# A change to a kernel

A Trainium2 kernel in Tile. Each change is traced through the code before it is run; then its result is given, and at the end why.

## The reference

~~~python
import jax, jax.numpy as jnp
from jax import lax
import numpy as np
D_MODEL = 1024
BATCH = 1
SEQ = 2048
DEPTH = 1
CHUNK = 64
Q_BLOCK = 128
N_HEADS = 8
D_LATENT = D_MODEL // 8
V_HEAD_DIM = 64
ATTN_WIDTH = N_HEADS * V_HEAD_DIM
IDX_HEADS = 8
IDX_DIM = 64
TOPK_MAX = 256
POOL_WINDOWS = (2, 4, 8, 16)
N_POOL_GROUPS = 4
POOL_WIDTH = D_MODEL // 2
POOL_GROUP = POOL_WIDTH // N_POOL_GROUPS
ROPE_THETA = 500000.0
ROPE_FRACTION = 4
D_FF = 11 * D_MODEL // 4
CONV_WIDTH = 3
LN_EPS = 1e-5
ALPHA = (2.0 * DEPTH) ** 0.25
BETA = (8.0 * DEPTH) ** -0.25
PROJ_SIZES = (N_HEADS * D_LATENT,
              D_LATENT,
              IDX_HEADS * IDX_DIM,
              IDX_HEADS,
              IDX_DIM,
              POOL_WIDTH,
              2 * D_MODEL)
PROJ_WIDTH = sum(PROJ_SIZES)
PROJ_SPLITS = tuple(int(v) for v in np.cumsum(PROJ_SIZES)[:-1])
kernel_name = "hybrid_sparse_pool_convffn_deepnorm"
def layer_norm(x, g, b):
    xf = x.astype(jnp.float32)
    mu = jnp.mean(xf, axis=-1, keepdims=True)
    var = jnp.mean(jnp.square(xf - mu), axis=-1, keepdims=True)
    return ((xf - mu) * lax.rsqrt(var + LN_EPS)).astype(x.dtype) * g + b
def rope_cos_sin(positions, dim):
    half = dim // ROPE_FRACTION // 2
    inv_freq = ROPE_THETA ** (-jnp.arange(half, dtype=jnp.float32) / half)
    ang = positions.astype(jnp.float32)[..., None] * inv_freq
    return jnp.cos(ang), jnp.sin(ang)
def apply_partial_rope(x, cos, sin):
    half = cos.shape[-1]
    r = 2 * half
    if x.ndim == 4:
        cos, sin = cos[:, :, None, :], sin[:, :, None, :]
    cos, sin = cos.astype(x.dtype), sin.astype(x.dtype)
    x1, x2 = x[..., :half], x[..., half:r]
    return jnp.concatenate([x1 * cos - x2 * sin, x2 * cos + x1 * sin, x[..., r:]], axis=-1)
def sparse_indexed_attention(q, k_lat, v_lat, q_idx, w_idx, k_idx):
    B, S, H, DL = q.shape
    topk = min(TOPK_MAX, S // 4)
    n_blocks = S // Q_BLOCK
    key_chunk = jnp.arange(S) // CHUNK
    attn_scale = DL ** -0.5
    idx_scale = IDX_DIM ** -0.5
    head_w_scale = IDX_HEADS ** -0.5
    gather = jax.vmap(lambda table, ids: table[ids])
    def one_block(blk):
        start = blk * Q_BLOCK
        qb = lax.dynamic_slice_in_dim(q, start, Q_BLOCK, axis=1)
        qib = lax.dynamic_slice_in_dim(q_idx, start, Q_BLOCK, axis=1)
        wib = lax.dynamic_slice_in_dim(w_idx, start, Q_BLOCK, axis=1)
        q_chunk = (start + jnp.arange(Q_BLOCK)) // CHUNK
        admissible = key_chunk[None, :] <= q_chunk[:, None]
        rel = jax.nn.relu(jnp.einsum('bqhd,bsd->bqhs', qib, k_idx).astype(jnp.float32) * idx_scale)
        idx_score = jnp.einsum('bqh,bqhs->bqs', wib.astype(jnp.float32) * head_w_scale, rel)
        idx_score = jnp.where(admissible[None], idx_score, -jnp.inf)
        _, sel = lax.top_k(idx_score, topk)
        valid = (sel // CHUNK) <= q_chunk[None, :, None]
        k_sel = gather(k_lat, sel)
        v_sel = gather(v_lat, sel)
        s = jnp.einsum('bqhd,bqkd->bqhk', qb, k_sel).astype(jnp.float32) * attn_scale
        s = jnp.where(valid[:, :, None, :], s, -jnp.inf)
        p = jax.nn.softmax(s, axis=-1).astype(v_sel.dtype)
        return jnp.einsum('bqhk,bqkd->bqhd', p, v_sel)
    out = lax.map(one_block, jnp.arange(n_blocks))
    return jnp.transpose(out, (1, 0, 2, 3, 4)).reshape(B, S, H, DL)
def multiscale_pool(u, w_pool, pool_scale):
    B, S, _ = u.shape
    cs = jnp.cumsum(u.astype(jnp.float32), axis=1)
    t = jnp.arange(S)
    means = []
    for g, w in enumerate(POOL_WINDOWS):
        csg = cs[..., g * POOL_GROUP:(g + 1) * POOL_GROUP]
        lagged = jnp.pad(csg, ((0, 0), (w, 0), (0, 0)))[:, :S]
        count = jnp.minimum(t + 1, w).astype(jnp.float32)[None, :, None]
        means.append((csg - lagged) / count)
    pooled = jnp.concatenate(means, axis=-1).astype(u.dtype) - u
    grouped = pooled.reshape(B, S, N_POOL_GROUPS, POOL_GROUP)
    mixed = jnp.einsum('bsgc,gcd->bsgd', grouped, w_pool).reshape(B, S, POOL_WIDTH)
    return mixed * pool_scale
def conv_ffn(x, conv_w, conv_b, w_up, w_down):
    h = x @ w_up
    h = lax.conv_general_dilated(h, conv_w[:, None, :], window_strides=(1,),
                                 padding=[(CONV_WIDTH - 1, 0)],
                                 dimension_numbers=('NWC', 'WIO', 'NWC'),
                                 feature_group_count=2 * D_FF) + conv_b
    gate, val = jnp.split(h, 2, axis=-1)
    return (jax.nn.silu(gate) * val) @ w_down
def setup_inputs(seed: int = 0) -> dict:
    key = jax.random.key(seed)
    ks = jax.random.split(key, 18)
    def nrm(k, shape, scale):
        return jax.random.normal(k, shape, jnp.float32) * scale
    x = nrm(ks[0], (BATCH, SEQ, D_MODEL), 1.0)
    offsets = jax.random.randint(ks[1], (BATCH, 1), 0, 4096, dtype=jnp.int32)
    positions = (offsets + jnp.arange(SEQ, dtype=jnp.int32)[None, :]).astype(jnp.int32)
    return {
        "x": x,
        "positions": positions,
        "w_in": nrm(ks[2], (DEPTH, D_MODEL, PROJ_WIDTH), D_MODEL ** -0.5),
        "w_uv": nrm(ks[3], (DEPTH, N_HEADS, D_LATENT, V_HEAD_DIM), D_LATENT ** -0.5),
        "w_attn_branch": nrm(ks[4], (DEPTH, ATTN_WIDTH, D_MODEL), ATTN_WIDTH ** -0.5),
        "w_pool": nrm(ks[5], (DEPTH, N_POOL_GROUPS, POOL_GROUP, POOL_GROUP), POOL_GROUP ** -0.5),
        "pool_scale": 1.0 + nrm(ks[6], (DEPTH, POOL_WIDTH), 0.1),
        "w_pool_branch": nrm(ks[7], (DEPTH, POOL_WIDTH, D_MODEL), POOL_WIDTH ** -0.5),
        "w_out": nrm(ks[8], (DEPTH, D_MODEL, D_MODEL), BETA * D_MODEL ** -0.5),
        "ln1_g": 1.0 + nrm(ks[9], (DEPTH, D_MODEL), 0.02),
        "ln1_b": nrm(ks[10], (DEPTH, D_MODEL), 0.02),
        "conv_w": nrm(ks[11], (DEPTH, CONV_WIDTH, 2 * D_FF), CONV_WIDTH ** -0.5),
        "conv_b": nrm(ks[12], (DEPTH, 2 * D_FF), 0.01),
        "w_ffn_up": nrm(ks[13], (DEPTH, D_MODEL, 2 * D_FF), D_MODEL ** -0.5),
        "w_ffn_down": nrm(ks[14], (DEPTH, D_FF, D_MODEL), BETA * D_FF ** -0.5),
        "ln2_g": 1.0 + nrm(ks[15], (DEPTH, D_MODEL), 0.02),
        "ln2_b": nrm(ks[16], (DEPTH, D_MODEL), 0.02),
    }
def reference(x, positions, w_in, w_uv, w_attn_branch, w_pool, pool_scale, w_pool_branch,
              w_out, ln1_g, ln1_b, conv_w, conv_b, w_ffn_up, w_ffn_down, ln2_g, ln2_b):
    B, S, _ = x.shape
    cos_q, sin_q = rope_cos_sin(positions, D_LATENT)
    cos_i, sin_i = rope_cos_sin(positions, IDX_DIM)
    for l in range(DEPTH):
        proj = x @ w_in[l]
        q, c_kv, q_idx, w_idx, k_idx, pool_in, gate_logits = jnp.split(proj, PROJ_SPLITS, axis=-1)
        q = apply_partial_rope(q.reshape(B, S, N_HEADS, D_LATENT), cos_q, sin_q)
        k_lat = apply_partial_rope(c_kv, cos_q, sin_q)
        q_idx = apply_partial_rope(q_idx.reshape(B, S, IDX_HEADS, IDX_DIM), cos_i, sin_i)
        k_idx = apply_partial_rope(k_idx, cos_i, sin_i)
        attn = sparse_indexed_attention(q, k_lat, c_kv, q_idx, w_idx, k_idx)
        attn = jnp.einsum('bshd,hde->bshe', attn, w_uv[l]).reshape(B, S, ATTN_WIDTH)
        branch_a = attn @ w_attn_branch[l]
        branch_b = multiscale_pool(pool_in, w_pool[l], pool_scale[l]) @ w_pool_branch[l]
        gate_a, gate_b = jnp.split(jax.nn.sigmoid(gate_logits), 2, axis=-1)
        mixed = (gate_a * branch_a + gate_b * branch_b) @ w_out[l]
        x = layer_norm(ALPHA * x + mixed, ln1_g[l], ln1_b[l])
        ffn = conv_ffn(x, conv_w[l], conv_b[l], w_ffn_up[l], w_ffn_down[l])
        x = layer_norm(ALPHA * x + ffn, ln2_g[l], ln2_b[l])
    return x
_drawn_inputs = setup_inputs
def setup_inputs(seed=0):
    import zlib
    import numpy as np
    out = dict(_drawn_inputs(seed))
    spreads = {}
    factors = {'ln1_g': 2.723, 'ln1_b': 2.801, 'conv_b': 8.0, 'ln2_g': 2.865, 'ln2_b': 2.858}
    for name, (base, spread) in spreads.items():
        noise = np.random.default_rng([zlib.crc32(name.encode()), seed]).standard_normal(out[name].shape)
        drawn = base * np.exp(spread * noise) if base else spread * noise
        out[name] = __import__('jax').numpy.asarray(drawn.astype(out[name].dtype))
    for name, factor in factors.items():
        out[name] = (out[name] * factor).astype(out[name].dtype)
    return out
~~~

## The kernel

This version passes the check below. Parts that the changes do not touch are left out, as marked.

~~~python
import math
from contextlib import ExitStack
import concourse.bass as bass
import concourse.tile as tile
from concourse import mybir
from concourse.masks import make_identity
from concourse._compat import with_exitstack
F32 = mybir.dt.float32
F32R = mybir.dt.float32r
BF16 = mybir.dt.bfloat16
F16 = mybir.dt.float16
I32 = mybir.dt.int32
AF = mybir.ActivationFunctionType
OP = mybir.AluOpType
PSUM = bass.MemoryType.PSUM
S, D = 2048, 1024
P = 128
NB = S // P
G = 512
NG = S // G
RB = G // P
DC = D // P
H, DL, VD = 8, 128, 64
IH, ID = 8, 64
TOPK = 256
PW = 512
WINDOWS = (2, 4, 8, 16)
HALO = 16
DFF = 2816
NF = DFF // P
EPS = 1e-5
ALPHA = 2.0 ** 0.25
C_Q, C_KV, C_IDX, C_POOL, C_GA, C_GB = 0, 1024, 1024, 1736, 2248, 3272
W_IDX = 712
ROT = 16
FREQS = [500000.0 ** (-i / ROT) for i in range(ROT)]
TWO_PI = (6.28125, 0.0019350051879882812, 3.019813448190689e-07, 1.0253376273028358e-11)
MAGIC = 12582912.0
PI32 = 3.1415925
NEG = -3e38
MASKED = -1e30
ULP = 0.6 * 2.0 ** -23
SCALE = DL ** -0.5
SPLIT = (0, 256, 448, 448, 640, 768, 896, 1024)
LAG = 2
LEAD = 2.5
SLACK = 3.0
NPRE = 2
OFF = (4,)
PB = 0
FW = ()
DG = 2
DQ = 0
MS = 'vector'
FIN = 1
GROUPS = ((0, 1), (2,), (3,))
P1AT = (2, 2)
P1N = 1
NFIRST = 1
FINE = "fine"
PAUSE = "pause"
GRAIN = 1
RATE = 0.75
CAP = 1.5
EARLY = 2
SWITCH = "A--"
NSH = (12, 4)
TAIL = ("DPP", "A--", "APV", "D--", "A--", "D--", "A--", "D--")
SCAN = 1.04
def drain(gen):
    for _ in gen:
        pass
class Clocks:
    def __init__(self):
        self.pe = self.dve = self.act = self.pool = 0.0
        self.work = {"dve": 0.0, "act": 0.0, "pool": 0.0}
    def slowest(self):
        return max(self.dve, self.act)
    def backlog(self):
        return self.slowest() - self.pe
class Paced:
    def __init__(self, engine, which, clocks):
        self._e, self._w, self._c = engine, which, clocks
    def __getattr__(self, name):
        f = getattr(self._e, name)
        if not callable(f) or name == "dma_start":
            return f
        def call(*args, **kw):
# ... lines 89 to 112 left out
    def __init__(self, nc, clocks):
        self.tensor = Paced(nc.tensor, "pe", clocks)
        self.vector = Paced(nc.vector, "dve", clocks)
        self.scalar = Paced(nc.scalar, "act", clocks)
        self.gpsimd = Paced(nc.gpsimd, "pool", clocks)
        self.sync = nc.sync
class Share:
    def __init__(self, gen, steps, of):
        self.gen, self.rate, self.credit, self.done = gen, steps / of, 0.0, False
    def tick(self):
        self.credit += self.rate
        while self.credit > 0 and not self.done:
            self.credit -= 1
            self.step()
    def step(self):
        try:
            next(self.gen)
        except StopIteration:
            self.done = True
    def flush(self):
        while not self.done:
            self.step()
class Weights:
    def __init__(self, k, specs, pool=True, first=False):
        self.k, self.specs, self.pool, self.first = k, specs, pool, first
        self.raw, self.parts, self.off = {}, {}, ()
    def load(self, i):
        if i < len(self.specs) and i not in self.raw:
            tiles = []
            for ap in self.specs[i]:
                t = self.k.raw(list(ap.shape))
                self.k.nc.sync.dma_start(t, ap)
                tiles.append(t)
            self.raw[i] = tiles
    def load_one(self, i, n):
        ap = self.specs[i][n]
        t = self.k.raw(list(ap.shape))
        self.k.nc.sync.dma_start(t, ap)
        return t
    def split(self, i, pool=None):
        pool = self.pool and i not in self.off if pool is None else pool
        if i < len(self.specs) and i not in self.parts:
            self.load(i)
            self.parts[i] = [self.k.split_new(t, pool=pool or self.first and (i, n) != (0, 0))
                             for n, t in enumerate(self.raw[i])]
            self.raw[i] = None
    def get(self, i, ahead=2):
        self.split(i)
        for j in range(1, ahead + 1):
            self.load(i + j)
        self.split(i + 1)
        return self.parts.pop(i)
class Kern:
    def __init__(self, ctx, tc, a, out):
# ... lines 167 to 169 left out
        self.const = ctx.enter_context(tc.tile_pool(name="const", bufs=1))
        self.big = ctx.enter_context(tc.tile_pool(name="big", bufs=42))
        self.mid = ctx.enter_context(tc.tile_pool(name="mid", bufs=8))
        self.sm = ctx.enter_context(tc.tile_pool(name="sm", bufs=4))
        self.p1 = ctx.enter_context(tc.tile_pool(name="p1", bufs=4, space=PSUM))
        self.p2 = ctx.enter_context(tc.tile_pool(name="p2", bufs=2, space=PSUM))
        self.dram = ctx.enter_context(tc.tile_pool(name="dram", bufs=1, space=bass.MemoryType.DRAM))
        self.n = 0
        self.credit = self.seen = 0.0
    def _name(self, s):
        self.n += 1
        return f"{s}{self.n}"
    def T(self, shape, dt=F32):
        return self.big.tile(shape, dt, tag="s4", name=self._name("b"))
    def raw(self, shape):
        return self.T(shape)
    def M(self, shape, dt=F32):
        return self.mid.tile(shape, dt, tag="s2", name=self._name("m"))
    def C(self, shape, dt=F32, name="c"):
        n = self._name(name)
        return self.const.tile(shape, dt, tag=n, name=n)
    def sml(self, shape, dt=F32, tag="t", bufs=None):
        return self.sm.tile(shape, dt, tag=tag, name=self._name(tag), bufs=bufs)
    def PS1(self, shape=(P, 512)):
        return self.p1.tile(list(shape), F32, tag="p1", name=self._name("p1_"))
    def PS2(self, shape=(P, 1024)):
        return self.p2.tile(list(shape), F32, tag="p2", name=self._name("p2_"))
    def DT(self, shape, dt=F32, name="d"):
        n = self._name(name)
        return self.dram.tile(shape, dt, tag=n, name=n)
    def split(self, hi, lo, src, pool=False):
        nc = self.nc
        if pool:
            nc.gpsimd.tensor_scalar(hi, src, 1.0, 1.0, op0=OP.mult, op1=OP.mult)
            nc.gpsimd.tensor_tensor(lo, src, hi.bitcast(F32), op=OP.subtract)
        else:
            nc.scalar.activation(hi, src, AF.Copy)
            nc.vector.tensor_tensor(lo, src, hi.bitcast(F32), op=OP.subtract)
    def split_new(self, src, pool=False):
        hi, lo = self.T(list(src.shape), F32R), self.T(list(src.shape), F32R)
        self.split(hi, lo, src, pool)
        return hi, lo
    def mm3(self, ps, ah, al, bh, bl, first, last):
        mm = self.nc.tensor.matmul
        mm(ps, ah, bh, start=first, stop=False)
        mm(ps, ah, bl, start=False, stop=False)
        mm(ps, al, bh, start=False, stop=last)
    def store(self, dst, src):
        self.stores.append((dst, src))
    def after(self, n, f):
        if n == 0:
            f()
        else:
            self.late.append([n, f])
    def flush(self):
        while self.late:
            self.late.pop(0)[1]()
# ... lines 227 to 249 left out
    def run_to_end(self, gen):
        for step in gen:
            self.turn(step)
    def settle(self):
        for _ in range(2):
            for dst, src in self.older:
                self.nc.sync.dma_start(dst, src)
            self.older, self.stores = self.stores, []
    def tables(self):
        nc = self.nc
        posf = self.M([NB, P])
        nc.vector.tensor_copy(posf, self.posi)
        inv = self.C([P, ROT], name="inv")
        for i, f in enumerate(FREQS):
            nc.gpsimd.memset(inv[:, i:i + 1], f)
        pp = self.PS1()
        nc.tensor.transpose(pp[:, :NB], posf, self.ident[:NB, :NB])
        pos = self.C([P, NB], name="pos")
        nc.vector.tensor_copy(pos, pp[:, :NB])
        self.cos = self.C([P, NB, ROT], name="cos")
        self.sin = self.C([P, NB, ROT], name="sin")
        n = NB * ROT
        ang = self.M([P, NB, ROT])
        nc.vector.tensor_tensor(ang, pos.unsqueeze(2).to_broadcast([P, NB, ROT]),
                                inv[:, None, :].to_broadcast([P, NB, ROT]), op=OP.mult)
        ang = ang.rearrange("p b r -> p (b r)")
        kf = self.M([P, n])
        for s in (2.0 ** 21, 2.0 ** 10, 1.0):
            nc.vector.tensor_scalar(kf, ang, 1.0 / (2 * math.pi * s), MAGIC, op0=OP.mult, op1=OP.add)
            nc.vector.tensor_scalar(kf, kf, MAGIC, None, op0=OP.subtract)
            for c in TWO_PI:
                nc.vector.scalar_tensor_tensor(ang, kf, -c * s, ang, op0=OP.mult, op1=OP.add)
        for tab, shift in ((self.sin, 0.0), (self.cos, math.pi / 2)):
            r = self.M([P, n])
            nc.vector.tensor_scalar(r, ang, shift, None, op0=OP.add)
            nc.vector.tensor_scalar(kf, r, PI32, -2 * math.pi, op0=OP.is_gt, op1=OP.mult)
            nc.vector.tensor_tensor(r, r, kf, op=OP.add)
            nc.vector.tensor_scalar(r, r, PI32, -PI32, op0=OP.min, op1=OP.max)
            nc.scalar.activation(tab.rearrange("p b r -> p (b r)"), r, AF.Sin)
        sc = self.M([4, P])
        nc.sync.dma_start(sc, self.a["pool_scale"].rearrange("o (g p) -> (o g) p", p=P))
        nc.tensor.transpose(pp[:, 16:20], sc, self.ident[:4, :4])
        nc.vector.tensor_copy(self.pscale, pp[:, 16:20])
        wp = self.T([P, 4, P])
        nc.sync.dma_start(wp, self.a["w_pool"][0].rearrange("g c d -> c g d"))
        self.wpool = self.C([P, 2, 4, P], F32R, name="wpool")
        self.split(self.wpool[:, 0], self.wpool[:, 1], wp)
    def setup(self):
        nc = self.nc
        self.ident = self.C([P, P], name="ident")
        make_identity(self.tc.nc, self.ident)
        self.mhalf = self.C([P, 1], name="mhalf")
        nc.gpsimd.memset(self.mhalf, -0.5)
        self.ws = self.C([P, NB, IH], name="ws")
        self.kst = self.C([P, S], F32R, name="kst")
        self.halo = self.C([P, 4, HALO], name="halo")
        nc.gpsimd.memset(self.halo, 0.0)
        self.rcount = self.C([P, HALO], name="rcount")
        for t in range(HALO):
            nc.gpsimd.memset(self.rcount[:, t:t + 1], 1.0 / (t + 1))
        self.pscale = self.C([P, 4], name="pscale")
        self.d_cv = [self.DT([G, DL], name="cv") for _ in range(NG)]
        self.d_xT = [[self.DT([P, 2, 2, G], name="xT") for _ in range(DC // 2)] for _ in range(NG)]
        self.d_qi = [self.DT([P, IH * ID], name="qi") for _ in range(NB)]
        self.d_kT = [self.DT([P, G], name="kT") for _ in range(NG)]
        self.d_q = [self.DT([P, H, G], name="q") for _ in range(NG)]
        self.d_gm = [self.DT([P, DC, 2, G], name="gm") for _ in range(NG)]
        self.d_msk = [self.DT([P, P * (b + 1)], BF16, name="msk") for b in range(NB)]
        self.d_at = [self.DT([P, 4, G], name="at") for _ in range(NG)]
        self.d_x1 = [self.DT([P, D], name="x1") for _ in range(NB)]
        self.I = {}
        w = self.a["w_in"][0]
        def cols(c0, n):
            v = w[:, c0:c0 + n].rearrange("(k p) c -> p k c", p=P)
            return [v[:, 0:4], v[:, 4:8]]
        wpb = self.a["w_pool_branch"][0].rearrange("(k p) c -> p k c", p=P)
        specs = []
        self.wi = Weights(self, [cols(C_IDX, 256), cols(C_IDX + 256, 256), cols(C_IDX + 512, 200)], pool=False,
                          first=True)
        for g in range(NG):
            specs += [cols(C_POOL + 256 * c, 256) for c in range(2)]
            specs += [cols(C_Q + 256 * c, 256) for c in range(4)]
            specs += [cols(C_GA + 256 * j, 256) for j in range(4)]
            for j in range(4):
                specs += [cols(C_GB + 256 * j, 256), [wpb[:, :, 256 * j:256 * j + 256]]]
        self.ab = Weights(self, specs)
        self.nab = len(specs) // NG
    def load_x(self, g, parts=1):
        self.xr[g] = [self.T([P, D]) for _ in range(RB)]
        self.load_x_part(g, 0, D // parts)
    def load_x_part(self, g, c0, c1):
        for rb, t in enumerate(self.xr[g]):
            self.nc.sync.dma_start(t[:, c0:c1], self.a["x"][0, (g * RB + rb) * P:(g * RB + rb + 1) * P, c0:c1])
    def transpose_rows(self, rows, out, banks=2):
        for c in range(DC // 2):
            if banks == 1:
                hi, lo = self.T([P, 2, G], F32R), self.T([P, 2, G], F32R)
                for i in range(2):
                    ps = self.PS1()
                    for rb in range(RB):
                        d0 = (2 * c + i) * P
                        self.nc.tensor.transpose(ps[:, rb * P:(rb + 1) * P], rows[rb][:, d0:d0 + P], self.ident)
                    self.split(hi[:, i], lo[:, i], ps)
                out.append((hi, lo))
# ... lines 354 to 356 left out
            for i in range(2):
                for rb in range(RB):
                    d0 = (2 * c + i) * P
                    self.nc.tensor.transpose(ps[:, i, rb * P:(rb + 1) * P], rows[rb][:, d0:d0 + P], self.ident)
            out.append(self.split_new(ps))
            yield 0.9
    def pre_transpose(self, g, pairs):
        out = []
        gen = self.transpose_rows(self.xr.pop(g), out)
        for _ in range(pairs):
            next(gen)
        self.early = (out, gen, pairs)
    def transpose_ahead(self, g, use):
        if self.early is None:
            self.pre_transpose(g, 1)
        (self.xt, gen, n), self.early = self.early, None
        for c in range(DC // 2):
            if c + 1 >= n:
                next(gen, None)
            use(c)
            for i, t in enumerate(self.xt[c]):
                self.store(self.d_xT[g][c][:, i], t.bitcast(F32))
            yield
    def load_parts(self, g, pairs):
        for c in pairs:
            parts = self.T([P, 2, G], F32R), self.T([P, 2, G], F32R)
            for i, t in enumerate(parts):
                self.nc.sync.dma_start(t.bitcast(F32), self.d_xT[g][c][:, i])
            self.xr.setdefault(g, []).append(parts)
    def proj_t(self, ps, w, c0, pairs=range(DC // 2)):
        for dc in (2 * c + i for c in pairs for i in range(2)):
            xh, xl = self.xt[dc // 2]
            wh, wl = w[dc // 4]
            i, j = dc % 2, dc % 4
            self.mm3(ps, wh[:, j, c0:c0 + P], wl[:, j, c0:c0 + P], xh[:, i], xl[:, i], dc == 0, dc == DC - 1)
            if i and dc + 1 < DC and (dc // 2) % GRAIN == GRAIN - 1:
                yield FINE
    def proj_r(self, ps, w, rb, n, pairs=range(DC // 2)):
        r = slice(rb * P, (rb + 1) * P)
        for dc in (2 * c + i for c in pairs for i in range(2)):
            xh, xl = self.xt[dc // 2]
            wh, wl = w[dc // 4]
            i, j = dc % 2, dc % 4
            self.mm3(ps, xh[:, i, r], xl[:, i, r], wh[:, j, :n], wl[:, j, :n], dc == 0, dc == DC - 1)
            if i and dc + 1 < DC and (dc // 2) % GRAIN == GRAIN - 1:
                yield FINE
# ... lines 403 to 421 left out
    def proj_index(self, g, done):
        nc = self.nc
        rows = [self.T([P, 704]) for _ in range(RB)]
        self.rows[g] = rows
        for c in range(3):
            if g == 0:
                self.wi_parts.append(self.wi.get(c))
            w = self.wi_parts[c]
            n = 256 if c < 2 else 200
            if c == 0:
                accs = [self.PS1() for _ in range(RB)]
                def use(pair):
                    for rb in range(RB):
                        drain(self.proj_r(accs[rb][:, :256], w, rb, 256, [pair]))
                yield from self.transpose_ahead(g, use)
                if g + 1 < NG:
                    self.load_x(g + 1)
                else:
                    self.ab.split(0)
                    self.load_parts(0, range(NFIRST))
            for rb in range(RB):
                if c == 0:
                    ps = accs[rb]
                else:
                    if (c, rb) == P1AT and g + 1 < NG:
                        self.pre_transpose(g + 1, P1N)
                    ps = self.PS1()
                    yield from self.proj_r(ps[:, :n], w, rb, n)
                b = g * RB + rb
                if c < 2:
                    nc.scalar.activation(rows[rb][:, c * 256:(c + 1) * 256], ps[:, :256], AF.Copy)
                else:
                    nc.scalar.activation(rows[rb][:, 512:640], ps[:, :128], AF.Copy)
                    nc.scalar.activation(rows[rb][:, 640:704], ps[:, 136:200], AF.Copy)
                    nc.scalar.activation(self.ws[:, b], ps[:, 128:136], AF.Copy, scale=IH ** -0.5)
                yield 2.6
            if c == 0 and g == 0:
                self.tables()
            if c == 1 and done:
                done()
    def finish_index(self, g):
        nc = self.nc
        rows = self.rows.pop(g)
        krs, kds = self.M([P, RB, DL]), self.M([P, RB, 2, ID])
        for rb in range(RB):
            b = g * RB + rb
            r = rows[rb]
            self.store(self.d_cv[g][rb * P:(rb + 1) * P, :], r[:, :DL])
            kr = krs[:, rb]
            self.rope((kr[:, 0:16], kr[:, 16:32]), (r[:, 0:16], r[:, 16:32]),
                      self.cos[:, b], self.sin[:, b], [P, ROT])
            nc.scalar.activation(kr[:, 32:], r[:, 32:DL], AF.Copy)
            v = r[:, 128:704].rearrange("p (h d) -> p h d", d=ID)
            cb = self.cos[:, b, ::2][:, None, :].to_broadcast([P, 9, 8])
            sb = self.sin[:, b, ::2][:, None, :].to_broadcast([P, 9, 8])
            self.rope((v[:, :, 0:8], v[:, :, 8:16]), (v[:, :, 0:8], v[:, :, 8:16]), cb, sb, [P, 9, 8])
            self.store(self.d_qi[b], r[:, 128:640])
            kd = kds[:, rb]
            nc.vector.tensor_copy(kd, r[:, 640:704][:, None, :].to_broadcast([P, 2, ID]))
        def transposes():
            self.keys(g, krs, kds)
        return transposes
    def keys(self, g, krs, kds):
# ... lines 485 to 487 left out
        for rb in range(RB):
            nc.tensor.transpose(pk[:, rb * P:(rb + 1) * P], krs[:, rb], self.ident)
            nc.tensor.transpose(pi[:, rb * P:(rb + 1) * P], kds[:, rb].rearrange("p a d -> p (a d)"), self.ident)
        kT = self.M([P, G])
        nc.scalar.activation(kT, pk, AF.Copy)
# ... lines 493 to 522 left out
    def store_q(self):
        g, c, rows = self.qpend.pop(0)
        for i in range(2):
            ps = self.PS1()
            for rb in range(RB):
                self.nc.tensor.transpose(ps[:, rb * P:(rb + 1) * P], rows[:, rb, i * DL:(i + 1) * DL], self.ident)
            t = self.M([P, G])
            self.nc.scalar.activation(t, ps, AF.Copy)
            self.nc.scalar.dma_start(self.d_q[g][:, 2 * c + i], t)
# ... lines 532 to 560 left out
        def first():
            nc.gpsimd.tensor_copy(self.halo[:, k], u[:, G:])
            add()
        def add():
            cur, s = st["cur"], st["s"]
            nxt = self.T([P, HALO + G])
            lo = HALO - (win - 2 * s)
            nc.gpsimd.tensor_tensor(nxt[:, lo:], cur[:, lo:], cur[:, lo - s:HALO + G - s], op=OP.add)
            st["cur"], st["s"] = nxt, 2 * s
        def last():
            add() if k else first()
            self.fins.append([FIN, less])
        def less():
            cur = st["cur"]
            p = self.M([P, G])
            nc.vector.scalar_tensor_tensor(p, cur[:, HALO:], 1.0 / win, u[:, HALO:], op0=OP.mult, op1=OP.subtract)
            if g == 0:
                t = self.sml([P, HALO], tag="head")
                nc.gpsimd.tensor_tensor(t[:, :win], cur[:, HALO:HALO + win], self.rcount[:, :win], op=OP.mult)
                nc.gpsimd.tensor_tensor(p[:, :win], t[:, :win], u[:, HALO:HALO + win], op=OP.subtract)
            t = self.T([P, 2, G], F32R)
            self.split(t[:, 0], t[:, 1], p)
            self.pooled.append(t)
        return [first] * (k > 0) + [add] * (k - 1) + [last]
    def lazy_step(self):
        for f in self.fins:
            f[0] -= 1
        if self.fins and self.fins[0][0] <= 0:
            self.fins.pop(0)[1]()
        if self.lazy:
            self.lazy.pop(0)()
# ... lines 592 to 604 left out
    def proj_gates(self, g):
# ... lines 606 to 618 left out
                def gate(dst=self.d_gm[g][:, 2 * j + i, 0], ps=ps):
                    ga = self.M([P, G])
                    nc.scalar.activation(ga, ps, AF.Sigmoid)
                    nc.scalar.dma_start(dst, ga)
                self.after(DG, gate)
                yield 5.2
        for j in range(4):
# ... lines 626 to 636 left out
            for i in range(2):
                ps = self.PS1()
                yield from self.proj_t(ps, w, i * P)
                def gate(ps=ps):
                    gb = self.M([P, G])
                    nc.scalar.activation(gb, ps, AF.Sigmoid)
                    gates.append(gb)
                self.after(DG, gate)
                yield 5.2
            if j == 3 and g + 1 < NG:
                self.load_parts(g + 1, range(NPRE, DC // 2))
            if j == 3 and g + 1 == NG:
                self.scores_to(1)
            (wh, wl), = self.ab.get(base + 5 + 2 * j)
            for i in range(2):
# ... lines 652 to 659 left out
                nc.vector.tensor_tensor(gates[i], ps, gates[i], op=OP.mult)
                self.store(self.d_gm[g][:, 2 * j + i, 1], gates[i])
                if j == 3 and g + 1 == NG:
                    self.scores_to(2 * i + 2)
                yield 2.6
    def index_scores(self, g):
# ... lines 666 to 668 left out
        def load(b):
            rows[b] = self.M([P, IH * ID])
            nc.sync.dma_start(rows[b], self.d_qi[b])
        def double(b):
            qd = doubled[b] = self.T([P, IH, 2, ID])
            nc.vector.tensor_copy(qd, rows.pop(b).rearrange("p (h d) -> p h d", d=ID)[:, :, None, :]
                                  .to_broadcast([P, IH, 2, ID]))
        def prepare(b):
            qd = doubled.pop(b)
            ps = self.PS2([P, IH, P])
            for h in range(IH):
                nc.tensor.transpose(ps[:, h], qd[:, h].rearrange("p a d -> p (a d)"), self.ident)
            parts[b] = self.split_new(ps)
        load(blocks[0])
        yield PAUSE
        double(blocks[0])
        yield PAUSE
        prepare(blocks[0])
        yield PAUSE
        for b in blocks:
            N = P * (b + 1)
            more = b + 1 in blocks
            if more:
                load(b + 1)
            qh, ql = parts.pop(b)
            if N <= 1024:
                spans = [(0, N)]
            else:
                spans = [(0, N - SPLIT[b // 2]), (N - SPLIT[b // 2], N)]
            tiles = [self.T([P, hi - lo]) for lo, hi in spans]
            self.I[b] = tiles
            for h in range(IH):
                if h == 3 and more:
                    double(b + 1)
                if h == 5 and more:
                    prepare(b + 1)
                wsc = self.ws[:, b, h:h + 1]
                for t, (lo, hi) in enumerate(spans):
                    nch = 1 if hi - lo <= 512 else 2
                    cw = (hi - lo) // nch
                    ps = self.PS2([P, 2, 512])
                    for c in range(nch):
                        ks = slice(lo + c * cw, lo + c * cw + cw)
                        nc.tensor.matmul(ps[:, c, :cw], qh[:, h], self.kst[:, ks], start=True, stop=False)
                        nc.tensor.matmul(ps[:, c, :cw], ql[:, h], self.kst[:, ks], start=False, stop=True)
                    rl = self.T([P, nch, cw])
                    nc.scalar.activation(rl, ps[:, :nch, :cw], AF.Relu, scale=ID ** -0.5)
# ... lines 716 to 723 left out
    def select(self, halves):
# ... lines 725 to 731 left out
        F = []
# ... lines 733 to 777 left out
        for _ in pend:
            pass
        for k, half in enumerate(halves):
# ... lines 781 to 801 left out
            for i, b in enumerate(half):
                N = P * (b + 1)
# ... lines 804 to 837 left out
    def attn_setup(self):
        v0, k0, v1, k1, w = self.vkw
        (a, b), (c, d) = self.split_new(k0), self.split_new(v0)
        self.uvh, self.uvl = self.split_new(w, pool=True)
        (e, f), (g, h) = self.split_new(k1, pool=True), self.split_new(v1, pool=True)
        self.kh, self.kl, self.vh, self.vl = [a, e], [b, f], [c, g], [d, h]
# ... lines 844 to 859 left out
    def split_q(self, b):
        q, m = self.qraw.pop(b)
        self.qs[b] = self.split_new(q, pool=b > 0) + (m,)
    def scores(self, b, hf):
# ... lines 864 to 874 left out
        N = P * (b + 1)
# ... lines 876 to 909 left out
    def values(self, b, hf):
        nc = self.nc
        st = self.unit.pop((b, hf))
        acc = []
        def av(kb, pt):
# ... lines 915 to 918 left out
            if kb == b:
                i = b % 2
                if i == 0:
                    self.pair[hf] = (self.T([P, 4, 2, P], F32R), self.T([P, 4, 2, P], F32R), [])
                oh, ol, rs = self.pair[hf]
                rs.append(st["r"])
                o = self.T([P, 4, P])
                nc.scalar.activation(o.rearrange("p h q -> p (h q)"), acc[0], AF.Copy)
                self.split(oh[:, :, i], ol[:, :, i], o, pool=PB <= b < NB - 1)
                if i == 1:
                    r = self.M([P, 2, 4, VD])
                    for n, v in enumerate(rs):
                        nc.gpsimd.tensor_copy(r[:, n], v.unsqueeze(2).to_broadcast([P, 4, VD]))
                    self.tails.append([2, lambda: tail(oh, ol, r)])
        def tail(oh, ol, r):
            u, v = self.PS1([P, 2, 2, P]), self.PS1([P, 2, 2, P])
            for j in range(2):
                for i in range(2):
                    nc.tensor.transpose(v[:, j, i], r[:, i, 2 * j:2 * j + 2].rearrange("p h e -> p (h e)"), self.ident)
            rs = self.M([P, 2, 2, P])
            nc.scalar.activation(rs, v, AF.Copy)
            for j in range(2):
                for i in range(2):
                    h4 = 2 * j + i
                    h = hf * 4 + h4
                    self.mm3(u[:, j], self.uvh[:, h], self.uvl[:, h], oh[:, h4], ol[:, h4], i == 0, i == 1)
            at = self.M([P, 2, 2, P])
            nc.vector.tensor_tensor(at, u, rs, op=OP.mult)
            g, rb = divmod(b - 1, RB)
            self.store(self.d_at[g][:, 2 * hf:2 * hf + 2, rb * P:(rb + 2) * P], at.rearrange("p j i q -> p j (i q)"))
        for kb in range(b + 1):
            ps = self.PS1([P, 4, P])
            for h4 in range(4):
                p = st["p"][h4][kb // 8]
                nc.tensor.transpose(ps[:, h4], p[:, (kb % 8) * P:(kb % 8 + 1) * P], self.ident)
            pt = self.T([P, 2, 512], F32R)
            self.split(pt[:, 0], pt[:, 1], ps.rearrange("p h q -> p (h q)"))
            self.avq.append(lambda kb=kb, pt=pt: av(kb, pt))
            self.advance(LAG)
            yield 1.1
    def advance(self, lag):
        for t in self.tails:
            t[0] -= 1
        while self.tails and self.tails[0][0] <= 0:
            self.tails.pop(0)[1]()
        while len(self.avq) > lag:
            self.avq.pop(0)()
    def attention_start(self):
        units = [(b, hf) for b in range(NB) for hf in range(2)]
        self.units = units
        self.ends = [0]
        for b, _ in units:
            self.ends.append(self.ends[-1] + b + 1)
        self.spos, self.sdone = 0.0, False
        def chain():
            for b, hf in units:
                for part in self.scores(b, hf):
                    yield part * (b + 1)
        self.schain = chain()
    def ahead(self, tpos):
        t = tpos + LEAD
        u = 0
        while u < len(self.units) and self.ends[u + 1] <= t:
            u += 1
        if u + 1 >= len(self.units):
            target = self.ends[-1] + 1
        else:
            part = (t - self.ends[u]) / (self.ends[u + 1] - self.ends[u])
            target = self.ends[u + 1] + part * (self.ends[u + 2] - self.ends[u + 1])
        self.scores_to(target)
    def scores_to(self, target):
        while not self.sdone and self.spos < target - 1e-6:
            step = next(self.schain, None)
            if step is None:
                self.sdone = True
            else:
                self.spos += step
    def attention(self):
        tpos = 0
        for u, (b, hf) in enumerate(self.units):
            self.ahead(tpos)
            self.scores_to(self.ends[u + 1])
            if u + 1 == len(self.units):
                self.wab = [self.mix_load("w_attn_branch", k, True) for k in range(4)]
            for _ in self.values(b, hf):
                tpos += 1
                self.ahead(tpos)
                yield
        for _ in range(3):
            self.advance(0)
    def load_norm(self, g, b):
        t = []
        for n in (g, b):
            v = self.T([P, D])
            self.nc.sync.dma_start(v, self.a[n].partition_broadcast(P).rearrange("p o d -> p (o d)"))
            t.append(v)
        return t
    def moments(self, y):
        nc = self.nc
        st = self.sml([P, 2, nc.vector.BN_STATS_DIM], tag="bn")
        for i in range(2):
            nc.vector.bn_stats(st[:, i], y[:, i * 512:(i + 1) * 512])
        mv = self.sml([P, nc.vector.BN_AGGR_DIM], tag="mv")
        nc.vector.bn_aggr(mv, st)
        return mv
    def layer_norm(self, y, gb):
        nc = self.nc
        mv = self.moments(y)
        v, r, t = (self.sml([P, 1], tag=x) for x in ("lv", "lr", "lt"))
        nc.gpsimd.tensor_scalar(v, mv[:, 1:2], EPS, None, op0=OP.add)
        self.rsqrt(r, t, v)
        nc.vector.scalar_tensor_tensor(y, y, mv[:, 0:1], gb[0], op0=OP.subtract, op1=OP.mult)
        nc.vector.scalar_tensor_tensor(y, y, r, gb[1], op0=OP.mult, op1=OP.add)
    def rsqrt(self, r, t, v):
        nc = self.nc
        nc.gpsimd.tensor_tensor(r, v, self.mhalf, op=OP.pow)
        nc.gpsimd.tensor_tensor(t, r, r, op=OP.mult)
        nc.gpsimd.tensor_tensor(t, t, v, op=OP.mult)
        nc.gpsimd.tensor_scalar(t, t, -0.5, 1.5, op0=OP.mult, op1=OP.add)
        nc.gpsimd.tensor_tensor(r, r, t, op=OP.mult)
    def mix_load(self, w, k, pool):
        t = self.T([P, D])
        self.nc.sync.dma_start(t, self.a[w][0, k * P:(k + 1) * P, :])
        return self.split_new(t, pool=pool)
    def mix_out(self):
        nc = self.nc
        def load_at(g):
            t = [self.T([P, 2, G]) for _ in range(2)]
            for i in range(2):
                nc.sync.dma_start(t[i], self.d_at[g][:, 2 * i:2 * i + 2])
            return t
        gms = []
        def load_gm(n):
            if n < NG * DC:
                gm = self.T([P, 2, G])
                nc.sync.dma_start(gm, self.d_gm[n // DC][:, n % DC])
                gms.append(gm)
# ... lines 1056 to 1135 left out
    def x1_rows(self, hf, q, rbs=range(RB)):
        t = []
        for rb in rbs:
            r = self.T([P, D])
            self.nc.sync.dma_start(r, self.d_x1[hf * 8 + q * RB + rb])
            t.append(r)
        return t
# ... lines 1143 to 1176 left out
    def ffn(self):
# ... lines 1178 to 1197 left out
        def hidden(ab, hh, hlow, lo=0, hi=1024, engine=nc.gpsimd):
            c = slice(lo, hi)
            engine.tensor_tensor(ab[0][:, c], ab[0][:, c], ab[1][:, c], op=OP.mult)
            nc.scalar.activation(hh[:, c], ab[0][:, c], AF.Copy)
            engine.tensor_tensor(hlow[:, c], ab[0][:, c], hh[:, c].bitcast(F32), op=OP.subtract)
        def project(ps, w, q):
            wh, wl = w
            for dc in range(DC):
                xh, xl = xts[q][dc // 2]
                self.mm3(ps[:, q], wh[:, dc], wl[:, dc], xh[:, dc % 2], xl[:, dc % 2], dc == 0, dc == DC - 1)
# ... lines 1208 to 1224 left out
        def norm_tick():
            for gen in list(norming):
                if next(gen, "end") == "end":
                    norming.remove(gen)
        def norm(acc, hf, gb, rb):
            where = {"P": nc.gpsimd, "V": nc.vector, "-": None}
            act, gain, shift = (where.get(x, x == "A") for x in (TAIL[rb] if hf else SWITCH))
            b = hf * 8 + rb
            norming.append(self.norm_stages(acc[rb], gb, act, gain, shift, self.out[0, b * P:(b + 1) * P, :]))
            norm_tick()
        def load_acc(acc, hf):
            t = self.T([P, D])
            nc.sync.dma_start(t, self.d_x1[hf * 8 + len(acc)])
            acc.append(t)
        def norms(acc):
            gb = self.load_norm("ln2_g", "ln2_b")
            for rb in range(8):
                norm(acc, 0, gb, rb)
                yield
            while norming:
                norm_tick()
                yield
        old, acc = None, []
        for hf in range(2):
            pend = []
            for f in range(NF):
# ... lines 1251 to 1302 left out
                if f == NF - 1 and hf == 0:
                    ahead = []
                    def transposed():
                        for r in (rows, None):
                            ahead.append([])
                            yield from self.transpose_rows(r or self.x1_rows(1, 1), ahead[-1])
                    tr = Share(transposed(), 8, 8)
                    tr.step()
                    tr.step()
                    for n, _ in enumerate(down(pend, acc)):
                        if n < 3 or n > 4:
                            tr.step()
                        yield
# ... lines 1316 to 1318 left out
                elif f == NF - 1:
                    gb = self.load_norm("ln2_g", "ln2_b")
                    for _ in down(pend, acc, done=lambda rb: norm(acc, 1, gb, rb)):
                        yield
                    while norming:
                        norm_tick()
                elif f and (hf == 0 or f > 2) and (hf == 0 or f < NF - 2):
                    drain(down(pend[:-1], acc, hf == 0 and f == 1))
                    pend = pend[-1:]
                yield
    def scores_and_selection(self, groups):
        for g in groups:
            yield from self.index_scores(g)
        blocks = [b for g in groups for b in range(g * RB, (g + 1) * RB) if b >= 2]
        h = len(blocks) // 2 if len(blocks) < 4 else 2
        yield from self.select([blocks[:h], blocks[h:]])
    def run(self):
        self.qpend, self.rows, self.wi_parts, self.keyed, self.selected = [], {}, [], -1, 1
        self.early, self.xr = None, {}
        self.qraw, self.qs, self.unit, self.avq, self.tails = {}, {}, {}, [], []
        self.pair = {}
        self.load_x(0, 2)
        self.posi = self.M([NB, P], I32)
        self.nc.sync.dma_start(self.posi, self.a["positions"].rearrange("o (b p) -> (o b) p", p=P))
        self.setup()
        self.wi.raw[0] = [self.wi.load_one(0, 0)]
        self.load_x_part(0, D // 2, D)
        self.wi.raw[0].append(self.wi.load_one(0, 1))
        self.pre_transpose(0, 2)
        self.wi.split(0)
        for groups in GROUPS:
            self.bg.append((lambda g=groups[-1]: self.keyed >= g, self.scores_and_selection(groups)))
        done = None
        for g in range(NG):
            self.run_to_end(self.proj_index(g, done))
            done = self.finish_index(g)
        self.load_parts(0, range(NFIRST, DC // 2))
        for g in range(NG):
            for i, step in enumerate(self.proj_pool(g)):
                if i == 1 and g == 0:
                    done()
                    self.wi_parts = None
                self.turn(step)
            self.run_to_end(self.proj_q(g))
            self.run_to_end(self.proj_gates(g))
# ... lines 1364 to 1370 left out
def hybrid_block(ctx, tc, a, out):
    Kern(ctx, tc, a, out).run()
_INS = ["x", "positions", "w_in", "w_uv", "w_attn_branch", "w_pool", "pool_scale", "w_pool_branch", "w_out",
        "ln1_g", "ln1_b", "conv_w", "conv_b", "w_ffn_up", "w_ffn_down", "ln2_g", "ln2_b"]
def kernel(**inputs):
    import numpy as np
    import concourse.bacc as bacc
    from concourse.bass_utils import run_bass_kernel_spmd
    nc = bacc.Bacc("TRN2", target_bir_lowering=False, num_devices=1)
    arrays, a = {}, {}
    for name in _INS:
        v = np.ascontiguousarray(inputs[name])
        arrays[f"in_{name}_dram"] = v
        a[name] = nc.dram_tensor(f"in_{name}_dram", v.shape, mybir.dt.from_np(v.dtype), kind="ExternalInput").ap()
    out = nc.dram_tensor("out_0_dram", (1, S, D), F32, kind="ExternalOutput").ap()
# ... lines 1386 to 1390 left out
~~~

## The check

Each version is built for the chip and then run in the instruction-level simulator with its race detector on. The run must end, and the outputs must be finite and agree with the reference within bounds. A version can fail by a data race, a semaphore race, a deadlock, NaN or inf, wrong values, a read of memory that it has not written, or a refusal by the build. The simulator fills memory that was never written with NaN and refuses most reads of bytes that still belong to an earlier tile. Tile gives a tile its slot at its first write; tiles of one tag take their slots in the order in which the code first writes them, while other ready work may be reordered; a deadlock over slots is found when the kernel is built.

## Change 1, to the kernel above

~~~diff
--- before.py
+++ after.py
@@ -42,10 +42,15 @@
 ULP = 0.6 * 2.0 ** -23
 SCALE = DL ** -0.5
 SPLIT = (0, 256, 448, 448, 640, 768, 896, 1024)
-LAG = 2
+LAG = 3
 LEAD = 2.5
 SLACK = 3.0
 NPRE = 2
+PN = (1, 1, 1)
+HD, HP = 3, 5
+XAT = 0
+SPC, SPN, SPG = 0, 1, 0
+TLAG = 3
 OFF = (4,)
 PB = 0
 FW = ()
@@ -65,7 +70,7 @@
 EARLY = 2
 SWITCH = "A--"
 NSH = (12, 4)
-TAIL = ("DPP", "A--", "APV", "D--", "A--", "D--", "A--", "D--")
+TAIL = ("DPP", "A--", "APV", "D--", "A--", "A--", "A--", "A--")
 SCAN = 1.04
 def drain(gen):
     for _ in gen:
@@ -286,9 +291,7 @@
             nc.vector.tensor_tensor(r, r, kf, op=OP.add)
             nc.vector.tensor_scalar(r, r, PI32, -PI32, op0=OP.min, op1=OP.max)
             nc.scalar.activation(tab.rearrange("p b r -> p (b r)"), r, AF.Sin)
-        sc = self.M([4, P])
-        nc.sync.dma_start(sc, self.a["pool_scale"].rearrange("o (g p) -> (o g) p", p=P))
-        nc.tensor.transpose(pp[:, 16:20], sc, self.ident[:4, :4])
+        nc.tensor.transpose(pp[:, 16:20], self.psc, self.ident[:4, :4])
         nc.vector.tensor_copy(self.pscale, pp[:, 16:20])
         wp = self.T([P, 4, P])
         nc.sync.dma_start(wp, self.a["w_pool"][0].rearrange("g c d -> c g d"))
@@ -375,7 +378,7 @@
                 next(gen, None)
             use(c)
             for i, t in enumerate(self.xt[c]):
-                self.store(self.d_xT[g][c][:, i], t.bitcast(F32))
+                self.spill.append((self.d_xT[g][c][:, i], t.bitcast(F32)))
             yield
     def load_parts(self, g, pairs):
         for c in pairs:
@@ -433,10 +436,13 @@
                 def use(pair):
                     for rb in range(RB):
                         drain(self.proj_r(accs[rb][:, :256], w, rb, 256, [pair]))
-                yield from self.transpose_ahead(g, use)
-                if g + 1 < NG:
-                    self.load_x(g + 1)
-                else:
+                n = 0
+                for _ in self.transpose_ahead(g, use):
+                    if n == (XAT if g else 3) and g + 1 < NG:
+                        self.load_x(g + 1)
+                    n += 1
+                    yield
+                if g + 1 == NG:
                     self.ab.split(0)
                     self.load_parts(0, range(NFIRST))
             for rb in range(RB):
@@ -454,6 +460,10 @@
                     nc.scalar.activation(rows[rb][:, 512:640], ps[:, :128], AF.Copy)
                     nc.scalar.activation(rows[rb][:, 640:704], ps[:, 136:200], AF.Copy)
                     nc.scalar.activation(self.ws[:, b], ps[:, 128:136], AF.Copy, scale=IH ** -0.5)
+                if c >= SPC and (g or c >= SPG):
+                    for _ in range(SPN):
+                        if self.spill:
+                            self.store(*self.spill.pop(0))
                 yield 2.6
             if c == 0 and g == 0:
                 self.tables()
@@ -680,11 +690,14 @@
                 nc.tensor.transpose(ps[:, h], qd[:, h].rearrange("p a d -> p (a d)"), self.ident)
             parts[b] = self.split_new(ps)
         load(blocks[0])
-        yield PAUSE
+        for _ in range(PN[0]):
+            yield PAUSE
         double(blocks[0])
-        yield PAUSE
+        for _ in range(PN[1]):
+            yield PAUSE
         prepare(blocks[0])
-        yield PAUSE
+        for _ in range(PN[2]):
+            yield PAUSE
         for b in blocks:
             N = P * (b + 1)
             more = b + 1 in blocks
@@ -698,9 +711,9 @@
             tiles = [self.T([P, hi - lo]) for lo, hi in spans]
             self.I[b] = tiles
             for h in range(IH):
-                if h == 3 and more:
+                if h == HD and more:
                     double(b + 1)
-                if h == 5 and more:
+                if h == HP and more:
                     prepare(b + 1)
                 wsc = self.ws[:, b, h:h + 1]
                 for t, (lo, hi) in enumerate(spans):
@@ -929,7 +942,7 @@
                     r = self.M([P, 2, 4, VD])
                     for n, v in enumerate(rs):
                         nc.gpsimd.tensor_copy(r[:, n], v.unsqueeze(2).to_broadcast([P, 4, VD]))
-                    self.tails.append([2, lambda: tail(oh, ol, r)])
+                    self.tails.append([TLAG, lambda: tail(oh, ol, r)])
         def tail(oh, ol, r):
             u, v = self.PS1([P, 2, 2, P]), self.PS1([P, 2, 2, P])
             for j in range(2):
@@ -1336,10 +1349,12 @@
         self.qpend, self.rows, self.wi_parts, self.keyed, self.selected = [], {}, [], -1, 1
         self.early, self.xr = None, {}
         self.qraw, self.qs, self.unit, self.avq, self.tails = {}, {}, {}, [], []
-        self.pair = {}
+        self.pair, self.spill = {}, []
         self.load_x(0, 2)
         self.posi = self.M([NB, P], I32)
         self.nc.sync.dma_start(self.posi, self.a["positions"].rearrange("o (b p) -> (o b) p", p=P))
+        self.psc = self.M([4, P])
+        self.nc.sync.dma_start(self.psc, self.a["pool_scale"].rearrange("o (g p) -> (o g) p", p=P))
         self.setup()
         self.wi.raw[0] = [self.wi.load_one(0, 0)]
         self.load_x_part(0, D // 2, D)
@@ -1351,6 +1366,8 @@
         done = None
         for g in range(NG):
             self.run_to_end(self.proj_index(g, done))
+            while self.spill:
+                self.store(*self.spill.pop(0))
             done = self.finish_index(g)
         self.load_parts(0, range(NFIRST, DC // 2))
         for g in range(NG):
~~~

### Trace

1. The hunks in order.
 - Constants: `LAG` goes 2 to 3. New are `PN`, `HD, HP`, `XAT`, `SPC, SPN, SPG` and `TLAG = 3`.
 - `TAIL`: entries 5 and 7 go from "D--" to "A--" (final norm rows).
 - `tables`: the local `sc` tile and its DMA go; the transpose reads `self.psc` ([4,128] F32, pool mid, tag s2).
 - `transpose_ahead`: stores of `xt` to `d_xT` go to the list `self.spill` (tag s4 tiles, [P,2,512] F32R).
 - `proj_index`: `load_x(g + 1)` moves inside the loop over `transpose_ahead` (tag s4, four [P,1024] tiles).
 - `proj_index`: one spill entry passes to `self.store` per row block.
 - `index_scores`: pauses and head numbers become constants (two hunks).
 - `values`: the tail counter 2 becomes `TLAG`.
 - `run`: `self.spill = []`, the early `self.psc` load, and a spill drain after each `proj_index`.

2. Names and values that repeat the old ones. `PN = (1, 1, 1)` gives one `yield PAUSE` at each of three places, as before. `HD, HP = 3, 5` equal the old literals 3 and 5. No instruction changes there.

3. `TAIL`. Is "A--" a legal entry? `act, gain, shift = (where.get(x, x == "A") ...)` gives True, None, None for "A--". Rows 1 and 4 of the old tuple already take these values, and `SWITCH` is "A--" too. The body of `norm_stages` is left out. The path taken by rows 5 and 7 is one that other rows take with tiles of the same shape.

4. `self.psc`. Who writes it before the transpose? `run` does `self.nc.sync.dma_start(self.psc, self.a["pool_scale"]...)` before `setup`, and `tables` runs only after c == 0 of g == 0. The read is `nc.tensor.transpose(pp[:, 16:20], self.psc, self.ident[:4, :4])`, with the same shape and dtype as `sc`.
 Does holding an s2 slot early starve the pool of 8? First writes up to that point are `posi`, `psc`, `posf`, `ang`, `kf` and two `r`: seven tiles, so no slot has to be reused before the transpose is written. Closed by `bufs=8`.

5. `load_x` moved. For g = 0 it happens at n == 3, the last of four trips. For g = 1 and 2 it happens at n == 0, after `use(0)`. `transpose_ahead` yields four times (DC // 2 = 4), so n takes 0, 1, 2, 3 and the load happens exactly once. `xr[g]` was popped by `pre_transpose(g, ...)`, and the new entry is `xr[g+1]`; the pop for it comes at `P1AT` = (2, 2), later.
 Can the four extra x tiles fill the 42 s4 slots at g = 2, n = 0? Counting tiles with uses still to come: index weights 12; x rows of g = 2, 4; xt pairs 0 and 1, 4; x rows of g = 3, 4; previous index rows, 4 if their stores are still queued. That is 28. Four more xt tiles and four new rows give at most 36.
 Background scoring for group (0, 1) waits on `self.keyed >= g` with g = 1. `keys(1)` is called as `done` at c == 1 of g = 2, after this point. The assignment of `keyed` itself is in left-out lines. By c == 1 the x rows would have been loaded in the old order as well, so the later peak does not grow from this.

6. `self.spill`. Does every store get issued before its reload? Each g pushes 4 pairs x 2 = 8 entries. `if c >= SPC and (g or c >= SPG)` is true for c = 0, 1, 2, and each of 12 row-block trips pops one. The eight entries are gone after c = 1; the `while self.spill` loop then finds nothing.
 The tiles stay live for `proj_r` through c = 2 anyway, so `xt` is not held materially longer. The first reload is `self.load_parts(0, range(NFIRST))` at g = 3, three groups after group 0's stores were queued. Group 3's own stores are queued by c = 1 of g = 3 and reloaded only in the gates of g = 2. The body of `turn`, which issues the queue, is partly left out. The yield count between these places is large.

7. `LAG = 3`. `advance` pops `while len(self.avq) > lag`, so three `av` closures wait instead of two. Each holds one more `pt` tile (one s4 slot, 4 KiB).
 Does PS1 (4 banks) get a second open accumulator across units? `acc` is local to `values`, and `av` closures run in queue order. The previous unit's final `av` copies `acc[0]` out at `kb == b` before the next unit's first `av` runs, so the accumulators stay in sequence. Where `acc` is allocated is left out. A total of s4 slots during attention cannot be formed.

8. `TLAG`. In which call does a tail run? `advance` first does `t[0] -= 1` for all tails and pops those at or below 0; only after that does it run `avq`. A tail appended by an `av` therefore starts counting at the next `advance`.
 Middle trip, unit (15, 0): its last `av` (kb 15) waits with 13 and 14. In unit (15, 1), kb = 0 pops 13, kb = 1 pops 14, kb = 2 pops 15 and appends `[3, ...]`. The calls at kb = 3, 4, 5 take it to 2, 1, 0, and it runs.

9. Last trip, unit (15, 1). After kb = 15 the queue holds kb 13, 14, 15. `attention` then does `for _ in range(3): self.advance(0)`.
 - Call 1: no tail is left to decrement; `avq` drains, and `av(15)` with i = 1 appends `[TLAG, ...]` = [3].
 - Call 2: 3 becomes 2.
 - Call 3: 2 becomes 1, and `self.tails[0][0] <= 0` is false.

 The loop ends with the tail still in `self.tails`. With the old value 2 the sequence was 2, 1, 0, and call 3 ran it, so the constant 3 in `range(3)` was exactly enough for the old counter. The diff does not touch that loop.

10. What did that tail write? b = 15 gives `divmod(14, 4)` = (3, 2), and hf = 1. The missing store is `self.d_at[3][:, 2:4, 256:512]`, the attention output of heads 4 to 7 for the last 256 rows. No other printed line writes those bytes. The printed callers of `advance` are `values` and `attention` alone; the rest of `mix_out` and part of `run` are left out, and none of the shown lines there flushes tails.

11. Who reads those bytes? `load_at(3)` in `mix_out` does `nc.sync.dma_start(t[i], self.d_at[g][:, 2 * i:2 * i + 2])`, and for i = 1 it takes all 512 columns, half of them never written. Tile orders it after the stores that exist, so it neither waits for ever nor races. The DRAM bytes hold the simulator's NaN fill. If the run gets past that load, they go into the mix, and rows 1792 to 2047 of x1 become NaN.

12. Weighing. Steps 2 to 6 close. Step 7 leaves only a slot count that cannot be formed. Step 9 is independent of schedule, since the program never contains the tail's instructions. The forecast is that the never-written quarter of `d_at[3]` is loaded as NaN and reported as NaN on the way or in the output. The neighbouring label, a refused read of unwritten memory, is the next most likely form of the same fault. A flush of tails in an unseen line is the only route to a pass.

Verdict before the run: it produces NaN or inf (chance of passing: 7 in 100).

### Result

The version produced NaN or inf.

~~~text
NonfiniteError: at81_183 has 65536 nan elements, 50%
~~~

## Trying a fix

Steps 9 to 11 found this. `at81` counts out to `d_at[3]`; 65536 is 128 x 2 x 256, the tail's unwritten block, 50% of the 131072 elements that `load_at(3)` reads for i = 1. The end drain must supply `TLAG + 1` calls, which keeps `TLAG = 3`.

~~~diff
--- before.py
+++ after.py
@@ -1018,5 +1018,5 @@
                 self.ahead(tpos)
                 yield
-        for _ in range(3):
+        for _ in range(TLAG + 1):
             self.advance(0)
     def load_norm(self, g, b):
~~~

Call 1 drains `avq` and appends the tail at 3; calls 2, 3 and 4 take it to 0, and the fourth runs it, so its store enters the queue before `attention` ends. The added call allocates only the tail's own tiles. Earlier units already run their tails. The remaining risk is a second fault in the late phases that the NaN hid, such as an unseen slot or queue condition; the build itself finished, which makes this unlikely. Chance of passing: 92 in 100.

The patched version passed the check.

The run confirms that one more call in the end drain lets the last tail run; the patched version was not run on a chip. The patch cures the fault: the missing instructions are now built. It gives up no part of the change. The run covers all hunks together, so none is proven alone.

## Why change 1 failed

The rule comes from the code. `advance` counts tails down before it empties `avq`, so a tail appended during one call needs one further call per count. The end drain must therefore make `TLAG + 1` calls. The kernel before the change was protected by the literal 2 in `self.tails.append`, which matched `range(3)`. `LAG = 3` plays no part, since call 1 empties the queue at any lag.

A chip run would be harmed too, since nothing computes these values and the load takes whatever the DRAM holds (not run).

The trace in hindsight. The forecast was right, by the right cause. Step 9 decided it, step 10 named the exact bytes, and step 11 the half-empty read.

Among the steps that leaned on left-out lines: the body of `norm_stages` in step 3; the `keyed` assignment in step 5; in step 6 `turn`, and the claim that group 3 is reloaded only in the gates of g = 2, where the printed line covers pairs 2 and 3; the place of `acc` in step 7; in step 11 the call of `load_at(3)` and the mix. The first result settles that no unseen line flushes the tails before the load. The patched version keeps `LAG = 3`, the moved `load_x` and the spill list, so those doubts did not fail the check.

To carry over. When a change raises a countdown or lag for deferred work, recount the final flush, since a literal trip count does not follow the change. Where the countdown comes before the append in each call, as here, the flush must cover the call that appends the last item plus its full count.
